# A change to a kernel

A Trainium2 kernel in raw Bass. Each change is traced through the code before it is run; then its result is given, and at the end why.

## The inputs

From the reference program:

~~~python
D_MODEL = 1024
BATCH = 1
SEQ = 1024
DEPTH = 1
CTX_LEN = 256
GRID_W = 64
GLA_HEADS = 4
GLA_DK = 128
GLA_DV = 256
GLA_KW = GLA_HEADS * GLA_DK
GLA_VW = GLA_HEADS * GLA_DV
GATE_RANK = 16
GATE_NORM = 16.0
CHUNK = 64
ROPE_BASE = 10000.0
POOL_WINDOWS = (2, 4, 8, 16)
POOL_GROUPS = 4
POOL_W = D_MODEL
POOL_GW = POOL_W // POOL_GROUPS
EPS = 1e-6
IN_SPLITS = (GLA_KW, GLA_KW, GLA_VW, GLA_VW, GATE_RANK, GATE_RANK, POOL_W, POOL_W, D_MODEL, D_MODEL)
D_IN = 2 * GLA_KW + 2 * GLA_VW + 2 * GATE_RANK + 2 * POOL_W + 2 * D_MODEL
HEAD_DIM = 64
ATT_W = D_MODEL // 2
NA_HEADS = ATT_W // HEAD_DIM
NA_ROWS_MAX = 8
NA_COLS = 16
NA_QCOLS = 16
SG_W = D_MODEL // 4
SG_GROUPS = 4
SG_CHUNK = 128
CV_W = D_MODEL // 4
CV_GROUPS = 4
CV_KERNEL = 31
MIX_W = ATT_W + SG_W + CV_W
N_IN = 3 * ATT_W + 2 * SG_W + 2 * CV_W
D_FF = 256 * ((8 * D_MODEL // 3 + 255) // 256)
FFN_KERNEL = 3
NEG_INF = -1e30
_drawn_inputs = setup_inputs
def setup_inputs(seed=0):
    out = dict(first_inputs(seed))
    for name, value in second_inputs(seed + 1).items():
        if name != "x":
            out[name + "_2"] = value
    return out
def setup_inputs(seed=0):
    import zlib
    import numpy as np
    out = dict(_drawn_inputs(seed))
    spreads = {}
    factors = {'b_mod': 4.782,
     'ctx_2': 3.207,
     'norm1_g_2': 5.269,
     'na_rpb_2': 7.679,
     'sg_norm_g_2': 8.0,
     'sg_norm_b_2': 23.446,
     'sg_b_2': 4.878,
     'cv_b_2': 64.0,
     'cv_norm_g_2': 57.01,
     'cv_norm_b_2': 177.796,
     'norm2_g_2': 3.541,
     'ffn_conv_b_2': 23.086}
    for name, (base, spread) in spreads.items():
        noise = np.random.default_rng([zlib.crc32(name.encode()), seed]).standard_normal(out[name].shape)
        drawn = base * np.exp(spread * noise) if base else spread * noise
        out[name] = __import__('jax').numpy.asarray(drawn.astype(out[name].dtype))
    for name, factor in factors.items():
        out[name] = (out[name] * factor).astype(out[name].dtype)
    return out
~~~

## The kernel

This version passes the check below. Parts that the changes do not touch are left out, as marked.

~~~python
from contextlib import ExitStack
import concourse.bass as bass
from concourse import mybir
F32 = mybir.dt.float32
F32R = mybir.dt.float32r
I32 = mybir.dt.int32
ACT = mybir.ActivationFunctionType
ALU = mybir.AluOpType
P = 128
D = 1024
KT = D // P
T = 1024
C = 256
TA = T + C
H = 512
EPS = 1e-6
HEADS, DK, DV = 4, 128, 256
CH = 128
NC = TA // CH
NCX = T // CH
# ... lines 21 to 26 left out
GROUPS = FT // 2
TAPS = 31
# ... lines 29 to 42 left out
    count, first = 0, []
# ... lines 44 to 61 left out
_COLS = [("norm_g", 8), ("b_mod", 24), ("gla_g", 2), ("pool_scale", 8), ("final_g", 8),
         ("ada_b", 48), ("norm1_g", 8), ("norm2_g", 8), ("sg_g", 2), ("sg_b", 2), ("cv_w", 2 * TAPS),
         ("cv_b", 2), ("cv_g", 2), ("cv_nb", 2), ("ff_w", 3 * FT), ("ff_b", FT), ("final_g2", 8)]
COL = {}
_at = 0
for _name, _n in _COLS:
    COL[_name] = _at
    _at += _n
NCOL = _at
def build(nc, modt, modw, cond, crow, cols, mats, tabs, hmask, inv, sgb, xT, ctxT, ctx2T, wall, wup, sgw, bias,
          out):
    ctx = ExitStack()
    with ctx:
# ... lines 75 to 83 left out
            n = (n + 31) // 32 * 32
            assert offset % 32 == 0 and offset + n <= nc.sbuf_usable_end, (name, offset + n)
            return nc.alloc_sbuf_tensor_at(name, shape, dt, offset=offset), offset + n
# ... lines 87 to 95 stand in the diff
        gain = keep("gain", [P, 2, KT])
        shift = keep("shift", [P, 2, KT])
        scale_b = keep("scale_b", [P, KT])
        cc = keep("cc", [P, KT, 2])
        mat = keep("mat", [P, 4, P])
        mod_sum = keep("mod_sum", [P, 2, 4])
        one = keep("one", [P, 1])
        tick = keep("tick", [P, 1])
        epsc = keep("epsc", [P, 1])
        eps2 = keep("eps2", [P, 1])
        both_gain = keep("both_gain", [P, KT])
# ... lines 107 to 112 stand in the diff
        g = ctx.enter_context(nc.psum_tensor("g", [P, 6, H], F32))
        proj_d = dram("proj_d", [T_POOL, P, TA])
        w_in = [sem("w_in0"), sem("w_in1")]
# ... lines 116 to 156 left out
        pt_d = dram("pt_d", [NCX, P, H])
        qi_d = dram("qi_d", [NCX, P, 1024])
# ... lines 159 to 292 left out
        KB = 1024
# ... lines 294 to 303 left out
        zcs, a = at("zcs", [P, 8, T], z_at)
        hpad, a = at("hpad", [P, 2, T + TAPS - 1], a)
        vsq, b = at("vsq", [P, NCX, C], a)
        vtok, c_ = at("vtok", [P, NCX, 256], b)
        sgw_sb, c_ = at("sgw_sb", [P, 4, P], c_)
        sgb_sb, _ = at("sgb_sb", [P, 2, P], c_)
# ... lines 310 to 319 left out
        heads_out = [at("ao0", [P, T], c_)[0], at("ao1", [P, T], z_at + 8 * KB)[0]]
# ... lines 321 to 327 left out
        kept_in, _ = at("kept_in", [P, 4, T], arena + 32 * KB)
        heads_in, _ = at("heads_in", [P, 3, T], arena + 96 * KB)
# ... lines 330 to 344 left out
        z_cv = sem("z_cv")
# ... lines 346 to 348 left out
        y_pe = sem("y_pe")
        y_act = sem("y_act")
        y_dve = sem("y_dve")
        sg_in = sem("sg_in")
# ... lines 353 to 371 left out
        at_ao = sem("at_ao")
# ... lines 373 to 405 left out
        def pe_tile(pe, t0, i=None, tiles=0, units=0, xhi=None, xlo=None, ready=(), between=None, begin=0):
# ... lines 407 to 409 left out
            for n in range(UNIT[t0 + 1] - u0):
# ... lines 411 to 413 left out
                first, last = pe_unit(pe, b, xhi, xlo, tokens, range(KT), range(0, 1024, P), bank,
# ... lines 415 to 417 left out
                last.then_inc(unit_done, 1)
# ... lines 419 to 483 left out
        def view(x, first, *dims):
            return bass.AP(x.tensor, x.offset + first, [x.ap[0]] + [list(d) for d in dims])
# ... lines 486 to 495 left out
        CHUNKS = [NCX, NCX + 1] + list(range(NCX))
# ... lines 497 to 506 left out
        def _(sp):
# ... lines 508 to 512 left out
            def first_weight(t):
                sp.dma_start(w_raw[:, t, :], wall[t]).then_inc(w_in[t], 16)
            mod_pair(0)
            sp.dma_start(col[:, :], cols).then_inc(const_in, 16)
# ... lines 517 to 530 left out
            def weights(first, last):
                with sp.Fori(first, last) as i:
                    for b in range(2):
                        sp.wait_ge(w_split, i * 2 + (b - 1))
                        sp.dma_start(w_raw[:, b, :], wall2[i, b]).then_inc(w_in[b], 16)
            def weight(t):
                sp.wait_ge(w_split, t - 1)
                sp.dma_start(w_raw[:, t % 2, :], wall[t]).then_inc(w_in[t % 2], 16)
            def p_load(p):
                c, b, more = CHUNKS[p], p % 2, CHUNKS[p] < NCX
                if p >= 2:
                    sp.wait_ge(p_kt, p - 1)
                    sp.wait_ge(p_vtr, p)
                    if CHUNKS[p - 1] < NCX:
# ... lines 545 to 618 left out
            for c in range(NCX):
                u_store(8 + c)
                if c + F_BUFS < NCX:
# ... lines 622 to 627 left out
            weights(T_POOL // 2 + 1, (T_PAIR + 5) // 2)
            weight(T_PAIR + 5)
            bias6 = bias.rearrange("r c (i j) q k -> r c i j q k", j=2)
# ... lines 631 to 637 stand in the diff
                i, k = s // 16, s % 16
                if s + 4 < STEPS:
                    sp.wait_ge(at_sc, s + 1)
# ... lines 641 to 645 left out
                if s == 44:
# ... lines 647 to 650 left out
                    sp.dma_start(kept_in[:, :, :], cs_d.rearrange("t p n -> p t n")).then_inc(kept_back, 16)
# ... lines 652 to 656 left out
                if s == 50:
                    sp.wait_ge(at_sp, 12)
                    sp.wait_ge(kept_out, 144)
                    sp.dma_start(heads_in[:, :, :], ao_d.rearrange("t p n -> p t n")).then_inc(kept_back, 16)
            weights((T_W2 + 7) // 2, NT // 2)
            sp.wait_ge(w_split, NT - 2)
            sp.dma_start(w_raw[:, 0, :], wall[NT - 1]).then_inc(w_in[0], 16)
# ... lines 664 to 680 left out
        def _(pool):
            def split(b, high, raw):
                pool.wait_ge(w_in[b], raw)
                nc.gpsimd.tensor_tensor(w_hi[:, b, :], w_raw[:, b, :], one[:, 0:1].to_broadcast([P, 1024]),
                                        ALU.mult).then_inc(w_high, 1)
                pool.wait_ge(w_high, high + 1)
                nc.gpsimd.tensor_tensor(w_lo[:, b, :], w_raw[:, b, :], w_hi[:, b, :],
# ... lines 688 to 693 left out
            def split_pairs(first, last):
                with pool.Fori(first, last) as i:
# ... lines 696 to 698 left out
            with pool.Fori(1, HALVES) as i:
                for b in range(2):
                    pool.wait_ge(w_high, i * 2 + (b + 2))
                    nc.gpsimd.tensor_tensor(w_lo[:, b, :], w_raw[:, b, :], w_hi[:, b, :],
# ... lines 703 to 766 left out
        def _(act):
# ... lines 768 to 800 left out
            def mod_rows(p):
# ... lines 802 to 804 left out
                act.activation(mod_row[:, p % 2, :], g[0:2, 4 + p % 2, 0:2 * P], ACT.Copy).then_inc(cond_ready, 1)
            def weight_high(t):
                act.wait_ge(w_in[t % 2], 16 * (t // 2) + 16)
                act.wait_ge(w_begun, t)
                act.activation(w_hi[:, t % 2, :], w_raw[:, t % 2, :], ACT.Copy).then_inc(w_high, 1)
# ... lines 810 to 849 left out
            act.activation(start_root, g[:, 2, 0:C], ACT.Sqrt, bias=epsc[:, 0:1]).then_inc(std_ready, 1)
# ... lines 851 to 856 left out
            def load_weight(t):
                act.wait_ge(w_split, t - 1)
                act.dma_start(w_raw[:, t % 2, :], wall[t]).then_inc(w_in[t % 2], 16)
# ... lines 860 to 883 left out
            def f_kept(c, l):
                b, m = c % 2, 1 << l
                act.wait_ge(f_rec, REC * c + 2 if l == 0 else rec(c, l - 1, 4))
                act.activation(inner(lq[:, l + 1], m), inner(bq[:, :, :], m), ACT.Copy).then_inc(f_cpy, 1)
                if l == 0:
                    act.activation(outer(bk[:, :, :], m), outer(kc[:, b], m), ACT.Copy)
                    act.activation(inner(lk[:, l], m), inner(kc[:, b], m), ACT.Copy).then_inc(f_cpy, 1)
                else:
                    act.wait_ge(f_rec, rec(c, l - 1, 5))
                    act.activation(inner(lk[:, l], m), inner(bk[:, :, :], m), ACT.Copy).then_inc(f_cpy, 1)
# ... lines 894 to 897 left out
            def p_last(p):
# ... lines 899 to 909 left out
                act.dma_start(kt_d[c].rearrange("p (a n) -> p a n", n=C), kt_at(b)).then_inc(p_out[b], 16)
            def p_chunk(p):
# ... lines 912 to 940 left out
                if more:
# ... lines 942 to 946 left out
                    for d in range(2):
                        act.activation(qi[:, d, :, 64 * d:64 * d + 64], bq[:, :, 64 * d:64 * d + 64],
                                       ACT.Copy).then_inc(f_cpy, 1)
# ... lines 950 to 999 left out
            def q_high(grp):
# ... lines 1001 to 1003 left out
                for n in (2 * grp, 2 * grp + 1):
                    act.activation(dh[:, grp % 2, n % 2, :], qd[:, n, :], ACT.Copy).then_inc(q_dh, 1)
# ... lines 1006 to 1037 left out
            def o_head(h, root, squares_too):
# ... lines 1039 to 1044 left out
                for v in range(2):
                    act.wait_ge(o_n, h * 2 + (v + 2))
                    act.activation(ah[:, h * 2 + v, :], oall[:, h * 2 + v, :], ACT.Copy).then_inc(o_h, 1)
# ... lines 1048 to 1068 left out
            def a_high(i, b, load):
                act.wait_ge(a_m, i * 2 + (b + 3))
                act.activation(bh[:, i * 2 + b, :], mix[:, i * 2 + b, :], ACT.Copy).then_inc(a_mh, 1)
# ... lines 1072 to 1130 left out
            def pair_k_high(n, part, src):
                tok = unit_tokens(part)
                for j in range(2):
                    act.activation(packed_k[n % 2][j][head_rows(j), tok], src[head_rows(j), 0:tok.stop - tok.start],
                                   ACT.Copy, scale=0.125).then_inc(at_hi, 1)
            def pair_q_high(n, part, src):
                for j in range(2):
                    act.activation(by_row(packed_q[n % 2][j][head_rows(j), :], part),
                                   by_block(src[head_rows(j), :]), ACT.Copy).then_inc(at_hi, 1)
            def pair_values(n, part, src, free):
                tok = unit_tokens(part)
                act.activation(values[n % 2][:, tok], src[:, 0:tok.stop - tok.start], ACT.Copy).then_inc(free, 1)
# ... lines 1143 to 1156 left out
            def branch_half(n, v):
                t, u = CV_ORDER[v], UNIT[T_CV] + 4 * n + v
                act.wait_ge(unit_done, u + 1)
                act.activation(zcs[:, t, half_of(n)], pb[u % 2][:, :],
                               ACT.Copy if t < 2 else ACT.Sigmoid if t < 4 else ACT.Gelu_apprx_tanh)\
# ... lines 1162 to 1171 left out
            act.dma_start(sgw_sb[:, :, :], sgw).then_inc(sg_in, 16)
            act.dma_start(sgb_sb[:, :, :], sgb).then_inc(sg_in, 16)
# ... lines 1174 to 1179 left out
            act.activation(ctx_root[:, :], g[:, 2, 0:C], ACT.Sqrt, bias=epsc[:, 0:1]).then_inc(std_ready, 1)
            for t in range(4):
                read_out(T_SG + t, zcs[:, 4 + t, :], ACT.Gelu_apprx_tanh)
# ... lines 1183 to 1185 left out
                        act.activation(xh[:, k, T:TA], ctx_raw[:, k, :], ACT.Identity,
                                       bias=modc[:, 24 + k:25 + k]).then_inc(xh_ready, 1)
            def pair_unit(u):
# ... lines 1189 to 1215 stand in the diff
            v.then_inc(y_act, 1)
            pair_values(0, 2, pair_unit(u_v + 2), bank_free[u_v % 2])
            for n in range(2):
                pair_q_high(0, n, pair_unit(u_q + n))
            queries_across(0)
            act.wait_ge(z_dve, 1)
# ... lines 1222 to 1230 stand in the diff
                           ACT.Sqrt, bias=epsc[:, 0:1]).then_inc(z_act, 1)
            def at_exp(s):
                b = s % 2
                act.wait_ge(at_nm, s + 1)
                act.activation(pr[:, b, 0:HL], pr[:, b, 0:HL], ACT.Exp, bias=tiny[:, b, 2:3],
                               accum_out=tiny[:, b, 3:4])
                act.activation(pr[:, b, HL:HL + C], pb[b][:, 0:C], ACT.Exp,
                               bias=tiny[:, b, 2:3], accum_out=tiny[:, b, 4:5]).then_inc(at_ex, 1)
            def at_heads(s):
# ... lines 1240 to 1243 left out
                act.activation(at_tokens(br, bc)(heads_out[i % 2][:, :]),
                               g[:, 4, P:2 * P].rearrange("p (r c) -> p r c", c=16), ACT.Copy)\
                   .then_inc(at_ao, 1)
                if s % 16 == 15 and i < 3:
                    act.wait_ge(at_ao, s // 2 + 1)
                    act.wait_ge(kept_out, 96 + 16 * i)
                    act.dma_start(ao_d[i], heads_out[i % 2][:, :]).then_inc(kept_out, 16)
            def at_beside(s):
# ... lines 1252 to 1256 left out
                if kind == "K":
                    pair_k_high(n, part, g[:, 5, :])
# ... lines 1259 to 1266 left out
            def conv_silu(t):
                act.wait_ge(z_dve, 6 + t)
                n, m = COL["cv_g"] + t, COL["cv_nb"] + t
                act.activation(zcs[:, t, :], zcs[:, t, :], ACT.Silu, scale=col[:, n:n + 1],
                               bias=col[:, m:m + 1]).then_inc(z_act, 1)
            def operand_high(dst, src):
                act.activation(mh[:, dst, :], src, ACT.Copy).then_inc(y_act, 1)
# ... lines 1274 to 1277 left out
            for s in range(STEPS):
# ... lines 1279 to 1282 left out
                act.activation(ptr[:, s % 2, :],
                               g[:, 2:4, :].rearrange("p a n -> p (a n)")[:, 0:HL + C], ACT.Copy)\
# ... lines 1285 to 1296 left out
                if s == 7:
                    act.wait_ge(z_act, 4)
                    act.dma_start(cs_d[2:4].rearrange("t p n -> p t n"), zcs[:, 0:2, :]).then_inc(kept_out, 16)
                if s == 45:
                    act.wait_ge(kept_back, 128)
                for j in KEPT_AT[s - 45] if 45 <= s < 48 else ():
                    operand_high(4 + j, kept_in[:, j, :])
                if 52 <= s < 55:
                    if s == 52:
                        act.wait_ge(kept_back, 144)
                    operand_high(s - 52, heads_in[:, s - 52, :])
            at_heads(STEPS - 1)
            act.wait_ge(at_ao, STEPS // 2)
            operand_high(3, heads_out[1][:, :])
# ... lines 1311 to 1327 left out
            def first_copy(v, dst):
                u = U_FF + v
                act.wait_ge(unit_done, u + 1)
                act.activation(dst, pb[u % 2][:, :], ACT.Copy).then_inc(bank_free[u % 2], 1)
# ... lines 1332 to 1353 left out
            def f_copy(t0, kt, tile, i=None):
                for n in range(2):
# ... lines 1356 to 1359 left out
                    act.activation(gp[:, kt, 1 + H * n:1 + H * n + H], pb[u % 2][:, :], ACT.Copy)\
                       .then_inc(bank_free[u % 2], 1)
            def f_silu(kt, tile, i=None):
                fb = COL["ff_b"] + tile
# ... lines 1364 to 1366 left out
                bias_of = col[:, fb:fb + 1] if i is None else col[:, bass.ds(i * 4 + fb, 1)]
                act.activation(sgm[:, kt, :], cb[:, kt, :], ACT.Silu, bias=bias_of).then_inc(f_sil, 1)
            def f_high(par, kt, tile, i=None):
# ... lines 1370 to 1372 left out
                act.activation(hh[:, par, kt, :], cb[:, kt, :], ACT.Copy).then_inc(f_hh, 1)
# ... lines 1374 to 1422 left out
        def _(dve):
            def mod_tile(kept, buf, landed, tile, row, ctx_done=None):
# ... lines 1425 to 1427 left out
                if ctx_done is not None:
                    nc.vector.tensor_tensor_reduce(
                        out=prod[:, :], in0=raw, in1=crow_sb[:, row + 1, :], scale=1.0,
                        scalar=0.0, op0=ALU.mult, op1=ALU.add,
                        accum_out=mod_sum[:, 1, kept:kept + 1]).then_inc(mod_ctx, 1)
                    dve.wait_ge(mod_ctx, ctx_done)
                nc.vector.tensor_tensor_reduce(
                    out=prod[:, :], in0=raw, in1=crow_sb[:, row, :], scale=1.0,
                    scalar=0.0, op0=ALU.mult, op1=ALU.add,
                    accum_out=mod_sum[:, 0, kept:kept + 1]).then_inc(mod_free, 1)
# ... lines 1438 to 1466 left out
            def start_mods(k):
# ... lines 1468 to 1471 left out
                nc.vector.tensor_scalar(gain[:, :, k], pb[k % 2][:, 2:4], scale_b[:, k:k + 1],
                                        col[:, ng:ng + 1], ALU.add, ALU.mult).then_inc(gain_ready, 1)
# ... lines 1474 to 1496 left out
            nc.vector.tensor_scalar(scale_b[:, :], col[:, bs:bs + 8], 1.0, None, ALU.add).then_inc(gain_ready, 1)
# ... lines 1498 to 1607 left out
            def p_chunk(p):
# ... lines 1609 to 1625 left out
                for d in range(2):
                    dve.wait_ge(p_av, 2 * p + 2)
                    step_, last = (-1, H + HEADS - 1) if d == 0 else (1, 0)
# ... lines 1629 to 1677 left out
            def q_gate(grp):
# ... lines 1679 to 1684 left out
                for u in range(4 * grp, 4 * grp + 4):
# ... lines 1686 to 1691 left out
                    nc.vector.scalar_tensor_tensor(
                        yb[:, u % 2, :], pb[unit % 2][:, :], col[:, scale + n:scale + n + 1],
# ... lines 1694 to 1704 left out
            with dve.Fori(0, HEADS) as h:
# ... lines 1706 to 1715 left out
                def norm_and_gate(v):
                    t, gg = h * 2 + v, COL["gla_g"] + v
# ... lines 1718 to 1721 left out
                    nc.vector.scalar_tensor_tensor(oall[:, t, :], oall[:, t, :], col[:, gg:gg + 1],
# ... lines 1723 to 1759 left out
            gb = COL["b_mod"] + 16
            nc.vector.tensor_tensor(modx[:, 16:24], modx[:, 16:24], col[:, gb:gb + 8], ALU.add)\
              .then_inc(gain_ready, 1)
            dve.wait_ge(mod_kept, 15)
            ab, fg = COL["ada_b"], COL["final_g"]
            gains(1, 24, col[:, ab:ab + 16], col[:, COL["norm1_g"]:COL["norm1_g"] + 8], 19)
            nc.vector.tensor_tensor(modx[:, 40:72], modx[:, 40:72], col[:, ab + 16:ab + 48], ALU.add)
            nc.vector.tensor_tensor(both_root[:, :], col[:, fg:fg + 8], col[:, fg:fg + 8], ALU.mult)\
              .then_inc(gain_ready, 1)
            dve.wait_ge(gain_ready, 24)
            nc.vector.tensor_tensor(both_gain[:, :], gain[:, 0, :], col[:, fg:fg + 8], ALU.mult)\
# ... lines 1771 to 1821 left out
            out_low(1, KT - 1)
            dve.wait_ge(sq_ready, SQ2)
            nc.vector.tensor_reduce(ctx_sum[:, :], ctx_sq[:, :, :].rearrange("p k n -> p n k"),
# ... lines 1825 to 1830 stand in the diff
            nc.vector.reciprocal(ctx_root[:, :], ctx_root[:, :]).then_inc(rstd_ready, 1)
            dve.wait_ge(rstd_ready, 6)
# ... lines 1833 to 1861 left out
            for t in range(2):
                v = nc.vector.tensor_tensor(hpad[:, t, half:half + T], zcs[:, t, :], zcs[:, 2 + t, :], ALU.mult)
# ... lines 1864 to 1904 stand in the diff
                                    ALU.subtract).then_inc(z_dve, 1)
            pair_k_low(1, 0, pb[u_k1 % 2], bank_free[u_k1 % 2])
            def at_stage(n):
# ... lines 1908 to 1914 left out
                        evicted(dve, PAIR_UNITS[2])
                nc.vector.tensor_copy(vs2[:, n % 2, :].rearrange("p (r c) -> p r c", c=32),
# ... lines 1917 to 1923 stand in the diff
                    zcs[:, 6 + t, :].rearrange("p (n q) -> p n q", q=CH),
# ... lines 1925 to 1931 stand in the diff
            def at_values(index, n, i):
                dve.wait_ge(at_vt, index + 1)
                if n is None:
                    if i >= 2:
                        dve.wait_ge(at_pv, 16 * (i - 1))
                    nc.vector.tensor_copy(vcx[:, i % 2, :], g[:, 5, 0:C]).then_inc(at_vtk, 1)
# ... lines 1938 to 1941 left out
            def at_scores(s):
# ... lines 1943 to 1949 left out
                nc.vector.tensor_tensor_reduce(
                    out=pr[:, b, 0:HL], in0=g[:, b, 0:HL], in1=at_bias[:, s % 4, :], scale=1.0, scalar=-3e38,
                    op0=ALU.add, op1=ALU.max, accum_out=tiny[:, b, 0:1]).then_inc(at_sc, 1)
                nc.vector.tensor_reduce(tiny[:, b, 1:2], pb[b][:, 0:C], mybir.AxisListType.X,
# ... lines 1954 to 1958 left out
            def at_beside(s):
# ... lines 1960 to 1963 left out
                if kind == "W":
# ... lines 1965 to 1968 left out
                    nc.vector.scalar_tensor_tensor(
                        x2[:, m, half], x2[:, m, half], col[:, COL["final_g"] + m:COL["final_g"] + m + 1],
# ... lines 1971 to 1979 left out
            def conv_power(q):
                if q == 0:
                    dve.wait_ge(z_act, 2)
                at_q = zcs[:, 2 + q // 2, H * (q % 2):H * (q % 2) + H]
                nc.vector.reciprocal(at_q, at_q).then_inc(z_dve, 1)
            def conv_scaled(t):
                dve.wait_ge(z_dve, 2 * t + 3)
                nc.vector.tensor_tensor(zcs[:, t, :], zcs[:, t, :], zcs[:, 2 + t, :], ALU.mult).then_inc(z_dve, 1)
            def operand_low(dst, src, count):
                dve.wait_ge(y_act, count)
                nc.vector.tensor_tensor(ml[:, dst, :], src, mh[:, dst, :], ALU.subtract).then_inc(y_dve, 1)
# ... lines 1991 to 1994 left out
            for s in range(STEPS):
# ... lines 1996 to 2013 left out
                if s in (45, 46):
                    dve.wait_ge(kept_back, 128)
# ... lines 2016 to 2031 stand in the diff
              .then_inc(gain_ready, 1)
            nc.vector.memset(gp[:, :, 0:1], 0.0)
# ... lines 2034 to 2086 left out
            def f_taps(units, kt, tile, i=None):
                fw = COL["ff_w"] + 3 * tile
# ... lines 2089 to 2092 left out
                for tap in range(3):
                    w = col[:, fw + tap:fw + tap + 1] if i is None else col[:, bass.ds(i * 12 + (fw + tap), 1)]
                    if tap == 0:
                        v = nc.vector.tensor_scalar(cb[:, kt, :], gp[:, kt, 0:T], w, None, ALU.mult)
                    else:
                        v = nc.vector.scalar_tensor_tensor(cb[:, kt, :], gp[:, kt, tap:tap + T], w,
                                                           cb[:, kt, :], ALU.mult, ALU.add)
                    v.then_inc(f_cv, 1)
                    if tap < 2:
                        dve.wait_ge(f_cv, step(3 * tile + tap + 1, i, 12))
# ... lines 2103 to 2174 left out
            def fin_normalised(n, m):
                half, gain_at = slice(H * n, H * n + H), COL["final_g2"] + m
# ... lines 2177 to 2196 left out
        def _(pe):
            for b in range(2):
                pe.sem_inc(bank_free[b], 1)
            def pe_half(t0, n, operands, ready=None):
# ... lines 2201 to 2203 left out
                first, last = pe_unit(pe, t0 % 2, operands[0], operands[1], half_of(n), range(KT),
                                      range(0, 1024, P), u % 2, ready)
                first.then_inc(w_begun, 1)
                last.then_inc(unit_done, 1)
# ... lines 2208 to 2236 left out
            for t in range(HALVES):
# ... lines 2238 to 2240 left out
                if t == 6:
                    pe.wait_ge(sq_used, US1)
                    pe.matmul(g[:, 2, 0:C], mean_d, start_sum, start=True, stop=True).then_inc(o_st, 1)
# ... lines 2244 to 2302 left out
            def p_keys(p):
# ... lines 2304 to 2308 left out
                for d in range(2):
                    for h in range(HEADS):
                        mm = pe.transpose(g[:, 4 + d, CH * h:CH * h + CH], kd[:, d, h, :], ident)
                mm.then_inc(p_ktr, 1)
            for p in range(NC):
                t0, more = T_ZA + 3 * p, CHUNKS[p] < NCX
# ... lines 2315 to 2342 left out
            for c in range(NCX):
# ... lines 2344 to 2367 left out
            for grp in range(4):
# ... lines 2369 to 2372 left out
                for m in range(2):
                    for half in range(2):
                        u = UNIT[T_POOL] + 4 * grp + 2 * m + half
                        pe.wait_ge(bank_free[u % 2], u // 2 + 1)
                        first, last = pe_unit(pe, t % 2, dh[:, grp % 2], dl[:, grp % 2],
# ... lines 2378 to 2381 left out
                        last.then_inc(unit_done, 1)
            def o_means(h):
                pe.wait_ge(o_sq, h + 1)
                pe.wait_ge(o_std, h + 1)
                for u in range(2):
                    for v in range(2):
                        mm = pe.matmul(g[:, u, :], mean_v, osq[:, v, H * u:H * u + H], start=(v == 0),
# ... lines 2389 to 2414 left out
            for n in range(2):
                for v in range(4):
                    pe_half(T_CV + 4 * n + v, n, (xh, xl), KT * (n + 3) + 1)
                    if n == 0 and v == 0:
                        out_means(1)
# ... lines 2420 to 2425 stand in the diff
                for t in range(2):
                    for n in range(2):
# ... lines 2428 to 2456 stand in the diff
                        mm = pe.matmul(g[r:r + 64, 2 * t + n // 4, CH * (n % 4):CH * (n % 4) + CH],
                                       vtok[:, n, 64 * q:64 * q + 64], sgw_sb[:, q, :], start=True, stop=True)
# ... lines 2459 to 2465 stand in the diff
                    pe.wait_ge(d_free, units_before(s))
                if index:
# ... lines 2468 to 2470 left out
                for c in range(2 if n is None else 4):
                    v = values[i % 2][:, T + P * c:T + P * c + P] if n is None else vs2[:, n % 2, P * c:P * c + P]
                    mm = pe.transpose(g[:, 5, P * c:P * c + P], v, ident)
                mm.then_inc(at_vt, 1)
            def at_scores(s):
# ... lines 2476 to 2489 left out
                pe.matmul(pb[s % 2][:, 0:C], q[:, block:block + P], keys[:, T:TA], start=True, stop=False)
                pe.matmul(g[:, s % 2, 0:HL], low, local(keys[rows, :]), start=False, stop=True)
                pe.matmul(pb[s % 2][:, 0:C], low, keys[rows, T:TA], start=False, stop=True).then_inc(at_s, 1)
            def at_output(s):
# ... lines 2494 to 2496 left out
                pe.transpose(g[:, 4, P:2 * P], osb[:, s // 2 % 2, :], ident).then_inc(at_ot, 1)
            def half_unit(dst, t0, tokens, operands, kts, first_col, begun, ended, last_ready=None):
                n = tokens.stop - tokens.start
                xhi, xlo = operands
                for k in kts:
                    if last_ready is not None and k == kts[-1]:
                        pe.wait_ge(y_dve, last_ready)
                    at_k = first_col + P * (k - kts[0])
                    for w, x in ((w_hi, xhi), (w_lo, xhi), (w_hi, xlo)):
                        mm = pe.matmul(dst[:, 0:n], w[:, t0 % 2, at_k:at_k + P], x[:, k, tokens],
                                       start=(begun and k == kts[0] and w is w_hi and x is xhi),
                                       stop=(ended and k == kts[-1] and x is xlo))
                        if k == kts[0] and w is w_hi and x is xhi:
                            first = mm
                return first, mm
            def at_beside(s):
# ... lines 2513 to 2518 left out
                        pe.wait_ge(d_free, d)
                    pe.wait_ge(at_vtk, values_seen(s))
# ... lines 2521 to 2527 stand in the diff
                                            range(4, 8), H * (part // 2 % 2), True, True)
                    if part % 4 == 0:
                        first.then_inc(w_begun, 1)
                    last.then_inc(d_done, 1)
                else:
# ... lines 2533 to 2536 left out
                    first, last = half_unit(g[:, 5, :], t0, unit_tokens(part), (xh, xl),
# ... lines 2538 to 2540 left out
                    if second:
                        last.then_inc(d_done, 1)
# ... lines 2543 to 2548 left out
            for s in range(STEPS):
# ... lines 2550 to 2554 left out
                for c in range(5):
                    mm = pe.transpose(g[:, 2 + c // 4, P * (c % 4):P * (c % 4) + P], pr[:, s % 2, P * c:P * c + P],
                                      ident)
# ... lines 2558 to 2572 left out
                for c in range(5):
                    n = P * (c + br) if c < 3 else P * (c - 3)
                    v = (vtk[:, bc % 2] if c < 3 else vcx[:, i % 2])[:, n + 64 * j:n + 64 * j + 64]
                    mm = pe.matmul(g[:, 4, 64 * j:64 * j + 64], ptr[:, s % 2, P * c:P * c + P], v,
# ... lines 2577 to 2583 stand in the diff
            for n in range(2):
                for p in range(4):
                    t0 = T_W2 + 4 + 4 * n + p
                    pe.wait_ge(w_split, t0 + 1)
                    for j in range(2):
# ... lines 2589 to 2595 stand in the diff
                    if n == 1 and p == 0:
                        res_mean(0)
            def f_up(group, i=None):
                for n in range(4):
                    pe_tile(pe, UP[group] + n, i, 12, 2 * F_UNITS, mh, ml)
            def f_down(group, i=None):
                pe.wait_ge(f_hl, step(2 * group + 2, i, 4))
                for h in range(2):
                    t0 = DOWN[group] + h
                    pe.wait_ge(w_split, step(t0 + 1, i, 12))
                    for m in range(4):
                        for n in range(2):
                            u = UNIT[t0] + 2 * m + n
                            pe.wait_ge(bank_free[u % 2], step(u // 2 + 1, i, F_UNITS))
                            first, last = pe_unit(pe, t0 % 2, hh[:, group % 2], hl[:, group % 2],
# ... lines 2611 to 2614 left out
                            last.then_inc(unit_done, 1)
# ... lines 2616 to 2636 left out
            last = GROUPS - 1
            for n in range(2):
                for m in range(KT):
                    t0, u = DOWN[last] + m // 4, DOWN_LAST + KT * n + m
# ... lines 2641 to 2643 left out
                    begun, ended = pe_unit(pe, t0 % 2, hh[:, last % 2], hl[:, last % 2],
# ... lines 2645 to 2652 left out
def arrays_of(inputs):
# ... lines 2654 to 2672 left out
    first = [up[0:1], up[1:2], up[FT:FT + 1], up[FT + 1:FT + 2]]
# ... lines 2674 to 2690 left out
    cw = f["cv_w_2"][0].reshape(TAPS, 2, P).transpose(2, 1, 0).reshape(P, 2 * TAPS)
    fw = f["ffn_conv_w_2"][0].reshape(3, FT, P).transpose(2, 1, 0).reshape(P, 3 * FT)
    vecs = {"norm_g": f["norm_g"], "b_mod": f["b_mod"], "gla_g": f["gla_norm_g"],
            "pool_scale": f["pool_scale"], "final_g": f["final_norm_g"], "ada_b": f["ada_b_2"],
            "norm1_g": f["norm1_g_2"], "norm2_g": f["norm2_g_2"], "sg_g": f["sg_norm_g_2"],
            "sg_b": f["sg_norm_b_2"], "cv_b": f["cv_b_2"], "cv_g": f["cv_norm_g_2"],
            "cv_nb": f["cv_norm_b_2"], "ff_b": f["ffn_conv_b_2"], "final_g2": f["final_norm_g_2"]}
    cols = np.concatenate([{"cv_w": cw, "ff_w": fw}[n] if n in ("cv_w", "ff_w") else columns(vecs[n])
# ... lines 2699 to 2727 left out
    for n, wdw in enumerate(WINDOWS):
# ... lines 2729 to 2770 left out
~~~

## The check

Each version is built for the chip and then run in the instruction-level simulator with its race detector on. The run must end, and the outputs must be finite and agree with the reference within bounds. A version can fail by a data race, a semaphore race, a deadlock, NaN or inf, wrong values, a read of memory that it has not written, or a refusal by the build. The simulator fills memory that was never written with NaN and refuses most reads of bytes that still belong to an earlier tile.

## Change 1, to the kernel above

~~~diff
--- before.py
+++ after.py
@@ -87,9 +87,6 @@
         def keep(name, shape, dt=F32):
             t, place["next"] = at(name, shape, place["next"], dt)
             return t
-        w_raw = keep("w_raw", [P, 2, 1024])
-        w_hi = keep("w_hi", [P, 2, 1024], F32R)
-        w_lo = keep("w_lo", [P, 2, 1024], F32R)
         col = keep("col", [P, NCOL])
         modx = keep("modx", [P, 72])
         modc = keep("modc", [P, 72])
@@ -107,6 +104,9 @@
         both_root = keep("both_root", [P, KT])
         dec = keep("dec", [P, NC, 8])
         vstat = keep("vstat", [P, 4, NCX])
+        w_raw = keep("w_raw", [P, 2, 1024])
+        w_hi = keep("w_hi", [P, 2, 1024], F32R)
+        w_lo = keep("w_lo", [P, 2, 1024], F32R)
         ident, mean_d, mean_v, mean_g = (mat[:, n, :] for n in range(4))
         arena = place["next"]
         pb = [ctx.enter_context(nc.psum_tensor(f"pb{i}", [P, H], F32)) for i in range(2)]
@@ -631,7 +631,7 @@
             def bias_load(s):
                 bc, br, j = step_of(s)
                 sp.dma_start(at_bias[:, s % 4, :], bias6[br, bc, s // 16, j]).then_inc(bias_in[s % 4], 16)
-            sp.wait_ge(y_act, 2)
+            sp.wait_ge(y_act, 3)
             for s in range(4):
                 bias_load(s)
             for s in range(STEPS):
@@ -1189,27 +1189,29 @@
                 act.wait_ge(unit_done, u + 1)
                 return pb[u % 2]
             u_k, u_v, u_q, u_k1, _ = PAIR_UNITS
-            act.wait_ge(y_pe, 2)
-            for n in range(NCX):
-                v = act.activation(vtok[:, n, :], g[:, n // 2, C * (n % 2):C * (n % 2) + C], ACT.Copy,
-                                   accum_out=vstat[:, 0, n:n + 1])
-            v.then_inc(y_act, 1)
-            pair_k_high(0, 0, pair_unit(u_k))
-            act.wait_ge(y_dve, 1)
+            def gating_tokens(first):
+                act.wait_ge(y_pe, 2 + first // 4)
+                for n in range(4):
+                    v = act.activation(vtok[:, first + n, :], g[:, 4 + n // 2, C * (n % 2):C * (n % 2) + C], ACT.Copy,
+                                       accum_out=vstat[:, 0, first + n:first + n + 1])
+                v.then_inc(y_act, 1)
+            gating_tokens(0)
+            for n in range(3):
+                pair_k_high(0, n, pair_unit(u_k + n))
+            gating_tokens(4)
+            act.wait_ge(y_dve, 2)
             act.wait_ge(xl_ready, 6 * KT)
             for n in range(NCX):
                 v = act.activation(vsq[:, n, :], vtok[:, n, :], ACT.Square, bias=vstat[:, 0, n:n + 1],
                                    accum_out=vstat[:, 1, n:n + 1])
             v.then_inc(y_act, 1)
-            act.wait_ge(y_act, 2)
+            act.wait_ge(y_act, 3)
             act.activation(vstat[:, 1, :], vstat[:, 1, :], ACT.Sqrt, scale=1.0 / C,
                            bias=epsc[:, 0:1]).then_inc(y_act, 1)
-            for n in (1, 2):
-                pair_k_high(0, n, pair_unit(u_k + n))
             pair_values(0, 0, pair_unit(u_v), bank_free[u_v % 2])
             keys_across(0)
             pair_values(0, 1, pair_unit(u_v + 1), bank_free[(u_v + 1) % 2])
-            act.wait_ge(y_dve, 3)
+            act.wait_ge(y_dve, 4)
             for n in range(NCX):
                 v = act.activation(vtok[:, n, :], vtok[:, n, :], ACT.Identity, scale=vstat[:, 1, n:n + 1],
                                    bias=vstat[:, 2, n:n + 1])
@@ -1222,9 +1224,9 @@
             act.activation(zcs[:, 2:4, :], zcs[:, 0:2, :], ACT.Square).then_inc(z_act, 1)
             for n in range(2):
                 if n == 0:
-                    act.wait_ge(y_pe, 3)
+                    act.wait_ge(y_pe, 4)
                 pair_k_high(1, n, pair_unit(u_k1 + n))
-            act.wait_ge(y_dve, 5)
+            act.wait_ge(y_dve, 6)
             act.dma_start(cs_d[0:2].rearrange("t p n -> p t n"), zcs[:, 6:8, :]).then_inc(kept_out, 16)
             act.wait_ge(z_pe, 2)
             act.activation(zcs[:, 2:4, :].rearrange("p t (u n) -> p (t u) n", u=2), g[:, 0:4, :],
@@ -1825,6 +1827,7 @@
                                     mybir.AxisListType.X, ALU.add).then_inc(sq_used, 1)
             dve.wait_ge(kept_out, 64)
             half = TAPS // 2
+            nc.vector.tensor_scalar(vstat[:, 3, 0:2], col[:, COL["sg_b"]:COL["sg_b"] + 2], float(C), None, ALU.mult)
             nc.vector.memset(hpad[:, :, 0:half], 0.0).then_inc(pads, 1)
             nc.vector.memset(hpad[:, :, half + T:half + T + half], 0.0).then_inc(pads, 1)
             dve.wait_ge(std_ready, 8)
@@ -1864,41 +1867,48 @@
             v.then_inc(pads, 1)
             dve.wait_ge(pads, 3)
             cw, cbias = COL["cv_w"], COL["cv_b"]
+            def conv_sum(t):
+                return g[:, 2 * t:2 * t + 2, :].rearrange("p a n -> p (a n)")
             for t in range(2):
-                nc.vector.tensor_scalar(zcs[:, t, :], hpad[:, t, 0:T], col[:, cw + TAPS * t:cw + TAPS * t + 1],
+                nc.vector.tensor_scalar(conv_sum(t), hpad[:, t, 0:T], col[:, cw + TAPS * t:cw + TAPS * t + 1],
                                         col[:, cbias + t:cbias + t + 1], ALU.mult, ALU.add).then_inc(z_cv, 1)
             def taps(first, last):
                 with dve.Fori(first, last) as tap:
                     for t in range(2):
                         dve.wait_ge(z_cv, tap * 2 + (t - 1))
                         nc.vector.scalar_tensor_tensor(
-                            zcs[:, t, :], hpad[:, t, bass.ds(tap, T)],
+                            conv_sum(t), hpad[:, t, bass.ds(tap, T)],
                             col[:, bass.ds(tap + (cw + TAPS * t), 1)],
-                            zcs[:, t, :], ALU.mult, ALU.add).then_inc(z_cv, 1)
+                            conv_sum(t), ALU.mult, ALU.add).then_inc(z_cv, 1)
             u_k, u_v, u_q, u_k1, _ = PAIR_UNITS
             taps(1, 5)
             for k in range(KT):
                 ctx_low(k)
-            taps(5, 14)
-            nc.vector.tensor_scalar(vstat[:, 3, 0:2], col[:, COL["sg_b"]:COL["sg_b"] + 2], float(C), None, ALU.mult)
-            dve.wait_ge(y_act, 1)
-            nc.vector.tensor_scalar(vstat[:, 0, :], vstat[:, 0, :], -1.0 / C, None, ALU.mult).then_inc(y_dve, 1)
-            dve.wait_ge(y_dve, 1)
             dve.wait_ge(y_pe, 1)
             for t in range(2):
-                nc.vector.scalar_tensor_tensor(sgb_sb[:, t, :], g[:, 4, P * t:P * t + P], vstat[:, 3, t:t + 1],
-                                               sgb_sb[:, t, :], ALU.mult, ALU.add)
-            for n, (first, last) in enumerate(((14, 17), (17, 18), (18, 20))):
+                v = nc.vector.scalar_tensor_tensor(sgb_sb[:, t, :], g[:, 4, P * t:P * t + P], vstat[:, 3, t:t + 1],
+                                                   sgb_sb[:, t, :], ALU.mult, ALU.add)
+            v.then_inc(y_dve, 1)
+            taps(5, 14)
+            for n, (first, last) in enumerate(((14, 17), (17, 18), (18, 19))):
                 pair_k_low(0, n, pb[(u_k + n) % 2], bank_free[(u_k + n) % 2])
                 taps(first, last)
-            dve.wait_ge(y_act, 3)
+            dve.wait_ge(y_act, 2)
+            nc.vector.tensor_scalar(vstat[:, 0, :], vstat[:, 0, :], -1.0 / C, None, ALU.mult).then_inc(y_dve, 1)
+            taps(19, 21)
+            dve.wait_ge(y_act, 4)
             nc.vector.reciprocal(vstat[:, 1, :], vstat[:, 1, :]).then_inc(y_dve, 1)
-            dve.wait_ge(y_dve, 2)
+            dve.wait_ge(y_dve, 3)
             nc.vector.tensor_tensor(vstat[:, 2, :], vstat[:, 0, :], vstat[:, 1, :], ALU.mult).then_inc(y_dve, 1)
-            for n, (first, last) in enumerate(((20, 23), (23, 25))):
+            for n, (first, last) in enumerate(((21, 24), (24, 26))):
                 taps(first, last)
                 pair_q_low(0, n, pb[(u_q + n) % 2], bank_free[(u_q + n) % 2])
-            taps(25, TAPS)
+            taps(26, TAPS - 1)
+            for t in range(2):
+                dve.wait_ge(z_cv, 2 * TAPS - 3 + t)
+                nc.vector.scalar_tensor_tensor(
+                    zcs[:, t, :], hpad[:, t, TAPS - 1:TAPS - 1 + T], col[:, cw + TAPS * t + TAPS - 1:cw + TAPS * t + TAPS],
+                    conv_sum(t), ALU.mult, ALU.add).then_inc(z_cv, 1)
             dve.wait_ge(z_pe, 1)
             nc.vector.tensor_tensor(zcs[:, 0:2, :].rearrange("p t (u n) -> p (t u) n", u=2),
                                     zcs[:, 0:2, :].rearrange("p t (u n) -> p (t u) n", u=2), g[:, 0:4, :],
@@ -1917,7 +1927,7 @@
                                       values[i % 2][:, 0:T].rearrange("p (r c) -> p r c", c=GRID_W)
                                       [:, :, first:first + 32]).then_inc(at_sp, 1)
             at_stage(0)
-            dve.wait_ge(y_pe, 3)
+            dve.wait_ge(y_pe, 4)
             for t in range(2):
                 n = COL["sg_g"] + t
                 v = nc.vector.scalar_tensor_tensor(
@@ -1925,7 +1935,7 @@
                     g[:, 2 * t:2 * t + 2, :].rearrange("p a (n q) -> p (a n) q", q=CH), col[:, n:n + 1],
                     sgb_sb[:, t, :].unsqueeze(1).to_broadcast([P, NCX, CH]), ALU.mult, ALU.add)
             v.then_inc(y_dve, 1)
-            dve.wait_ge(y_dve, 4)
+            dve.wait_ge(y_dve, 5)
             nc.vector.tensor_tensor(zcs[:, 6:8, :], zcs[:, 6:8, :], zcs[:, 4:6, :], ALU.mult)\
               .then_inc(y_dve, 1)
             pair_k_low(1, 1, pb[(u_k1 + 1) % 2], bank_free[(u_k1 + 1) % 2])
@@ -2016,16 +2026,16 @@
                     part = r1[:, half_of(s - 45)]
                     nc.vector.reciprocal(part, part).then_inc(rstd_ready, 1)
                 for j in KEPT_AT[s - 45] if 45 <= s < 48 else ():
-                    operand_low(4 + j, kept_in[:, j, :], 5 + j)
+                    operand_low(4 + j, kept_in[:, j, :], 6 + j)
                 if 52 <= s < 55:
-                    operand_low(s - 52, heads_in[:, s - 52, :], s - 43)
+                    operand_low(s - 52, heads_in[:, s - 52, :], s - 42)
                 dve.wait_ge(at_pv, s + 1)
                 dve.wait_ge(at_r, s + 1)
                 if s >= 4:
                     dve.wait_ge(at_ot, s // 2 - 1)
                 nc.vector.tensor_scalar(osb[:, s // 2 % 2, 64 * b:64 * b + 64], g[:, 4, 64 * b:64 * b + 64],
                                         tiny[:, b, 6:7], None, ALU.mult).then_inc(at_o, 1)
-            operand_low(3, heads_out[1][:, :], 12)
+            operand_low(3, heads_out[1][:, :], 13)
             gains_x = COL["norm2_g"]
             nc.vector.scalar_tensor_tensor(gain[:, 0, :], modx[:, 56:64], 1.0,
                                            col[:, gains_x:gains_x + 8], ALU.add, ALU.mult)\
@@ -2420,6 +2430,12 @@
                     if n == 1 and v == 3:
                         pe.wait_ge(sq_used, US2)
                         pe.matmul(g[:, 2, 0:C], mean_d, ctx_sum[:, :], start=True, stop=True).then_inc(o_st, 1)
+            pe.wait_ge(sg_in, 32)
+            for q in range(4):
+                t, r = q // 2, 64 * (q % 2)
+                mm = pe.matmul(g[r:r + 64, 4, P * t:P * t + P], mean_v[:, 0:64], sgw_sb[:, q, :], start=True,
+                               stop=True)
+            mm.then_inc(y_pe, 1)
             for t in range(4):
                 pe_tile(pe, T_SG + t)
             def conv_means(src):
@@ -2428,29 +2444,28 @@
                         mm = pe.matmul(g[:, 2 * t + n, :], mean_g, src[:, t, H * n:H * n + H], start=True,
                                        stop=True)
                 mm.then_inc(z_pe, 1)
+            def gating_transposes(first):
+                for n in range(4):
+                    for t in range(2):
+                        o = CH * (first + n)
+                        mm = pe.transpose(g[:, 4 + n // 2, C * (n % 2) + P * t:C * (n % 2) + P * t + P],
+                                          zcs[:, 6 + t, o:o + CH], ident)
+                mm.then_inc(y_pe, 1)
             evicted(pe, UNIT[T_PAIR])
-            pe.wait_ge(sg_in, 32)
-            for q in range(4):
-                t, r = q // 2, 64 * (q % 2)
-                mm = pe.matmul(g[r:r + 64, 4, P * t:P * t + P], mean_v[:, 0:64], sgw_sb[:, q, :], start=True,
-                               stop=True)
-            mm.then_inc(y_pe, 1)
-            for n in range(NCX):
-                for t in range(2):
-                    o = (2 * n + t) * P
-                    mm = pe.transpose(g[:, o // H, o % H:o % H + P], zcs[:, 6 + t, CH * n:CH * n + CH], ident)
-            mm.then_inc(y_pe, 1)
+            pe.wait_ge(y_dve, 1)
+            gating_transposes(0)
             pe.wait_ge(xl_ready, 6 * KT)
             pe.wait_ge(xh_ready, 6 * KT)
             pe_tile(pe, T_PAIR)
+            pe.wait_ge(y_act, 1)
+            gating_transposes(4)
             pe_tile(pe, T_PAIR + 1)
             pe_tile(pe, T_PAIR + 2)
             pe.wait_ge(z_cv, 2 * TAPS)
-            pe.wait_ge(y_act, 1)
             conv_means(zcs[:, 0:2, :])
             def gating_products():
                 pe.wait_ge(z_dve, 1)
-                pe.wait_ge(y_act, 4)
+                pe.wait_ge(y_act, 5)
                 for n in range(NCX):
                     for q in range(4):
                         t, r = q // 2, 64 * (q % 2)
@@ -2459,7 +2474,7 @@
                 mm.then_inc(y_pe, 1)
             pe_tile(pe, T_PAIR + 3, between=gating_products)
             pe.wait_ge(z_act, 1)
-            pe.wait_ge(y_dve, 4)
+            pe.wait_ge(y_dve, 5)
             conv_means(zcs[:, 2:4, :])
             def at_transposed(s, index, n, i):
                 if s is not None:
@@ -2521,7 +2536,7 @@
                 if kind == "W":
                     t0 = T_W2 + part // 4
                     if part == 0:
-                        pe.wait_ge(y_dve, 9)
+                        pe.wait_ge(y_dve, 10)
                     if part % 4 == 0:
                         pe.wait_ge(w_split, t0 + 1)
                     first, last = half_unit(g[:, 5, :], t0, slice(H * (part % 2), H * (part % 2) + H), (mh, ml),
@@ -2577,7 +2592,7 @@
                                    start=(c == 0), stop=(c == 4))
                 mm.then_inc(at_pv, 1)
             at_output(STEPS - 1)
-            pe.wait_ge(y_dve, 12)
+            pe.wait_ge(y_dve, 13)
             def res_mean(n):
                 pe.wait_ge(sq_used, US2 + 7 * n + 7)
                 pe.matmul(g[:, n, :], mean_d, f_spare[:, n, :], start=True, stop=True).then_inc(o_st, 1)
@@ -2589,7 +2604,7 @@
                         u = UNIT[T_W2] + KT * n + 2 * p + j
                         pe.wait_ge(bank_free[u % 2], u // 2 + 1)
                         first, last = half_unit(pb[u % 2], t0, half_of(n), (mh, ml), range(4), H * j, True, True,
-                                                13 if n == 0 and p == 0 and j == 0 else None)
+                                                14 if n == 0 and p == 0 and j == 0 else None)
                         if j == 0:
                             first.then_inc(w_begun, 1)
                         last.then_inc(unit_done, 1)
~~~

### Trace

1. Hunks in order.
   - `w_raw`, `w_hi`, `w_lo` are allocated after `vstat` instead of before `col`.
   - SP waits `y_act` 3, was 2, before `bias_load`.
   - ACT: `gating_tokens(first)` reads g banks 4-5 in two rounds. The three `pair_k_high` calls come together, and the waits move to `y_dve` 2, `y_act` 3, `y_dve` 4.
   - ACT: `y_pe` 4 and `y_dve` 6 replace 3 and 5.
   - DVE: the `vstat[:, 3]` write goes before the `hpad` memsets.
   - DVE: convolution sums move from `zcs[:, 0:2]` to g banks 0-3. The last tap writes `zcs`, the `sgb_sb` update is earlier with its own `y_dve` increment, and taps are regrouped.
   - DVE: `y_pe` 4, `y_dve` 5, `operand_low` counts each plus one.
   - PE: `mean_v` products precede T_SG, transposes come in two rounds in banks 4-5, and waits are renumbered.

2. Allocation. The same tensors are kept, and each size is rounded to 32 bytes by `n = (n + 31) // 32 * 32`. Order does not change the sum, so `arena = place["next"]` is unchanged. Every offset stays 32-byte aligned and users go by name. No space is gained or lost.

3. Tap counts. The two initial `tensor_scalar` calls give `z_cv` 2. Ranges are 1-5, 5-14, 14-17, 17-18, 18-19, 19-21, 21-24, 24-26, 26-30, with no gap: taps 1 to 29, 58 increments, total 60. The last tap adds 2, total 62 = 2 * TAPS, what PE awaits. In the loop, tap 1, t=0 waits 1; tap 15, t=1 waits 30; tap 29, t=1 waits 58. The final tap waits `2 * TAPS - 3 + t`, 59 and 60, matching `tap*2+(t-1)` at tap 30. Each read-modify-write on DVE is therefore behind the completion of its predecessor on the same t.

4. Operand legality. `conv_sum(t)` is `g[:, 2t:2t+2, :]` merged to [P, 1024] fp32, contiguous over two banks. The output is 4-byte, and `scalar_tensor_tensor` takes `hpad` from SBUF and one tensor from PSUM. The Trainium skill's PSUM page allows one PSUM tensor input and 4-byte writes for VectorE. The first access is a full write, so nothing unwritten is read.

5. Does anyone else touch banks 0-3 while the taps run? Before them, PE writes `g[:, 2, 0:C]` from `ctx_sum`, and ACT reads it into `ctx_root` with a `std_ready` increment. DVE passes `wait_ge(std_ready, 8)` before the reciprocal of `ctx_root`, so that read is complete. `out_means(1)` comes earlier on PE; its consumer lines are left out, though PE and ACT are in order around it. T_SG and T_PAIR tiles go to `pb`. The transposes now use `4 + n // 2`, banks 4 and 5. The next PE write into 0-3 is `conv_means(zcs[:, 0:2, :])` after `z_cv` 62, when the last `conv_sum` read has finished. The removed `y_act` 1 wait there guarded ACT reads of banks 0-3, which no longer exist. No overlap.

6. Bank 4 handover. PE: `mean_v` products into `g[r:r+64, 4, ...]`, `y_pe` 1. DVE waits `y_pe` 1, reads both halves, `v.then_inc(y_dve, 1)`. PE waits `y_dve` 1 before `gating_transposes(0)`: n=0 and 1 in bank 4, n=2 and 3 in bank 5, columns 0-127 up to 384-511. `y_pe` 2. ACT with first=0 waits 2+0 and copies `vtok[:, 0..3]`; `y_act` 1. PE waits it, transposes chunks 4-7 into the same banks, `y_pe` 3. ACT with first=4 waits 2+1=3; `y_act` 2. The column mapping `C*(n%2)+P*t` agrees with the read `C*(n%2)` to +C. The next user, attention's `g[:, 5]`, follows PE's wait for `y_act` 5.

7. Is bank 4 free at the earlier product place? The old `evicted(pe, UNIT[T_PAIR])` no longer precedes it. The printed bank-4 users before are the `mod_rows` and the key transposes of the first layer, far earlier. The out projection uses `pb`. Lines of `out_means` are left out, so its banks are not shown. No printed line conflicts.

8. `sgw_sb` and `sgb_sb`: PE waits `sg_in` 32, both transfers at full count. DVE's `sgb_sb` update follows `y_pe` 1, which follows that wait. Does the early wait block? ACT issues both loads before `ctx_root` and before the `read_out(T_SG + t)` loop, so nothing printed makes them need T_SG. Lines just before are left out.

9. `vstat[:, 3, 0:2]`, written without an increment, becomes a pointer scalar later, which the VectorE page warns can be stale. Two memsets with `pads` follow, and `dve.wait_ge(pads, 3)` stands before the taps. DVE is in order, so the wait covers it. ACT's `accum_out` writes go to rows 0 and 1, different bytes.

10. The statistics chain. `y_act` 2, DVE scales row 0, `y_dve` 2 (1 was `sgb_sb`). ACT waits 2, squares, `y_act` 3; waits 3, Sqrt, `y_act` 4. DVE waits 4, reciprocal, `y_dve` 3; waits 3, product, `y_dve` 4. ACT waits 4, normalises, `y_act` 5; PE's products wait 5. ACT's read of its own `vtok` is covered by `y_dve` 2, which lies behind `y_act` 2.

11. Deadlock? PE needs `y_dve` 1; DVE reaches it after taps 1-4 and `ctx_low`, which need ACT's context operand, made in the loop of the T_SG read-outs and before `gating_tokens(0)`. PE then runs T_PAIR. Its third unit needs the first bank back: ACT `pair_k_high(0, 0)` after `y_act` 1, DVE `pair_k_low(0, 0)` after tap 13. Both run without later PE work. ACT's third `pair_k_high` completes from T_PAIR, then `y_pe` 3 arrives, then `y_act` 2 meets DVE after tap 18. T_PAIR+1 is freed by ACT's `pair_values`, the third behind `y_dve` 4, which DVE gives before tap 21. T_PAIR+2 feeds the query steps after taps 23 and 25. The last taps need nothing from PE. No cycle.

12. Moved `pair_k_high` parts 1 and 2: they used to follow ACT's own `xl_ready` wait. PE waits `xl_ready` and `xh_ready` at 6 * KT before T_PAIR, so `unit_done` carries it. The `at_hi` order stays keys, values, queries. SP's `y_act` 3 is again the squares' completion, as 2 was.

13. Tail counts. `y_pe` 4 is the gating products; ACT and DVE both await 4. `y_dve`: gating 5, product 6 (ACT awaits 6 for `cs_d`), kept lows 7-10 (PE awaits 10), heads 11-13 (PE awaits 13), last 14 (PE passes 14). `y_act`: kept highs 6-9 = 6+j, s=52 gives 10 = s-42, last 13. All agree. PE's `y_dve` 5 before the second `conv_means` follows DVE's read of banks 0-3.

14. DVE's subtraction rereads `zcs[:, 0:2]` after `z_pe` 1, itself behind `z_cv` 62. The value chain is the same fp32 sum in the same tap order. `zcs[:, 0:2]` was last read by the `hpad` product, behind `pads` 3.

15. Weighing: no fault was found. The riskiest new access is the tap sums in banks 0-3, closed before by `dve.wait_ge(std_ready, 8)` and after by `pe.wait_ge(z_cv, 2 * TAPS)`. The unseen `out_means` banks and the lines before the `sg_in` loads keep some doubt. The forecast is that this version passes.

Verdict before the run: it passes the check (chance of passing: 87 in 100).

### Result

The version passed the check. It also gave the right result on a Trainium2 chip.

## Why change 1 passed

A near version failed with a data race:

~~~text
RaceCondition: Single-core race (core 0)
WRITE(mh_147) without proper synchronization with prior op READ(mh_147) which is PE instruction #7583, but this WRITE is only synchronized with PE instructions through #7572.
Prior Instruction I-16232 :  PE Matmult out=[dt.float32@pb1_set:[[512, 128], [1, 512]]] in=[dt.float32r@mh_147_set+3072:[[8192, 128], [1, 512]], dt.float32r@w_lo_68_set+1408:[[2048, 128], [1, 128]]] start_tensor_calc=False stop_tensor_calc=False tile_size=(128, 128) tile_position=(0, 0) 
[cut]
~~~

From that version to this one:

~~~diff
--- before.py
+++ after.py
@@ -2605,5 +2605,5 @@
                         pe.wait_ge(bank_free[u % 2], u // 2 + 1)
                         first, last = half_unit(pb[u % 2], t0, half_of(n), (mh, ml), range(4), H * j, True, True,
-                                                13 if n == 0 and p == 0 and j == 0 else None)
+                                                14 if n == 0 and p == 0 and j == 0 else None)
                         if j == 0:
                             first.then_inc(w_begun, 1)
~~~

It holds because the renumbering of `y_dve` is complete. This count is the easiest thing to break, since the change adds one increment after the `sgb_sb` update. The rule is in the code. The gating chain gives 1 to 6, the kept lows 7 to 10, the head lows 11 to 13, and `operand_low(3, heads_out[1][:, :], 13)` gives 14. That last instruction first waits for `y_act` 13, ACT's write of `mh[:, 3, :]`. So the `14` in `half_unit` covers both `mh[:, 3, :]` and `ml[:, 3, :]` before the k = 3 products.

The near version kept `13` there. PE had already passed `pe.wait_ge(y_dve, 13)`, so its guard added nothing. The message's PE read is at `mh_147` +3072, which is tile 3, with `w_lo_68` +1408 = 1024 + 384, which is slot 1 and k = 3. That fits the first unit's guarded k. The message names only a WRITE of `mh_147`, synchronised with PE through #7572 while the read is #7583. The writer is likely ACT's `operand_high(3, heads_out[1][:, :])`.

The convolution sums in banks 0 to 3 stay ordered by `dve.wait_ge(std_ready, 8)` before and `pe.wait_ge(z_cv, 2 * TAPS)` after.

The trace in hindsight. The forecast was right. Step 13 decided it: it counted `y_dve` to 14 and `y_act` to 13, which is exactly what the near version missed, though step 15 ranked the tap sums as riskier. Step 12 is false in "The `at_hi` order stays keys, values, queries": the printed `pair_values` increments `free`, a `bank_free` semaphore, and the printed `at_hi` increments come from `pair_k_high` and `pair_q_high`. Steps 5 and 7 rested on the left-out lines of `out_means`, and step 8 on those before the `sg_in` loads. The clean run settles these doubts for this version: no race or deadlock was found, and the chip's result was right.

To carry over. When a change adds an increment early on a shared counting semaphore, recount every later wait down to the last consumer, including counts passed as function arguments. Check that each final guard that is to cover a later increment exceeds the count its engine has already waited for.
